# A change to a kernel

A Trainium2 kernel in Tile for eight cores. Each change is traced through the code before it is run; then its result is given, and at the end why.

## The inputs

From the reference program:

~~~python
D_MODEL = 1024
BATCH = 1
SEQ = 2048
DEPTH = 1
N_MIXERS = 2
D_RNN = 1280
LRU_BLOCKS = 16
LRU_BLOCK_W = D_RNN // LRU_BLOCKS
CONV_W = 4
LRU_C = 8.0
N_HEADS = 16
N_KV_HEADS = 4
HEAD_DIM = 64
GROUP = N_HEADS // N_KV_HEADS
WINDOW = 128
ATT_BLOCK = WINDOW
Q_DIM = N_HEADS * HEAD_DIM
KV_DIM = N_KV_HEADS * HEAD_DIM
QKV_DIM = Q_DIM + 2 * KV_DIM
N_GROUPS = 4
EXPERTS_PER_GROUP = 8
N_EXPERTS = N_GROUPS * EXPERTS_PER_GROUP
TOP_K = 2
D_EXPERT = 512
MOE_BLOCK = 128
ALPHA = (2 * DEPTH) ** 0.25
BETA = (8 * DEPTH) ** -0.25
LN_EPS = 1e-5
N_REC_LAYERS = (DEPTH + N_MIXERS - 1) // N_MIXERS
N_ATT_LAYERS = DEPTH // N_MIXERS
kernel_name = 'hybrid_rglru_swa_sink_alibi_hmoe'
~~~

The reference program's inputs, by name, type and shape, before any split over the cores:

~~~text
x: bfloat16 [1, 2048, 1024]
rec_w_in: bfloat16 [1, 1024, 2560]
rec_conv_w: bfloat16 [1, 4, 1280]
rec_conv_b: bfloat16 [1, 1280]
rec_w_r: bfloat16 [1, 16, 80, 80]
rec_b_r: bfloat16 [1, 1280]
rec_w_i: bfloat16 [1, 16, 80, 80]
rec_b_i: bfloat16 [1, 1280]
rec_lambda: bfloat16 [1, 1280]
rec_w_out: bfloat16 [1, 1280, 1024]
att_w_qkv: bfloat16 [0, 1024, 1536]
att_sinks: bfloat16 [0, 16]
att_w_o: bfloat16 [0, 1024, 1024]
moe_w_group: bfloat16 [1, 1024, 4]
moe_b_group: bfloat16 [1, 4]
moe_w_expert: bfloat16 [1, 1024, 32]
moe_b_expert: bfloat16 [1, 32]
moe_w1: bfloat16 [1, 32, 1024, 512]
moe_w3: bfloat16 [1, 32, 1024, 512]
moe_w2: bfloat16 [1, 32, 512, 1024]
ln_g: bfloat16 [1, 2, 1024]
ln_b: bfloat16 [1, 2, 1024]
~~~

## The kernel

This version passes the check below.

~~~python
import concourse.bass as bass
from concourse import mybir
from concourse.masks import make_identity
from concourse.libnrt import PhysicalAddress, get_dma_mask_from_physical, logical_to_physical_core_id
ACT = mybir.ActivationFunctionType
ALU = mybir.AluOpType
AX = mybir.AxisListType
BF = mybir.dt.bfloat16
F32 = mybir.dt.float32
U32 = mybir.dt.uint32
I32 = mybir.dt.int32
RG = [list(range(8))]
ALPHA = 2.0 ** 0.25
AHI = 1.1875
EPS = 1e-5
NM = 10
NK = 8
T = 256
CAP = 224
CORES = ("core_a", "core_b", "hbm")
def input_shard_spec():
    return {}
def kernel(tc, ins, outs):
    nc = tc.nc
    out = outs[0]
    pid = nc.partition_id()
    v, s, g, te = nc.vector, nc.scalar, nc.gpsimd, nc.tensor
    import contextlib
    with contextlib.ExitStack() as ctx:
        E = ctx.enter_context
        dp = E(tc.tile_pool(name="dram", bufs=1, space=bass.MemoryType.DRAM))
        pp = E(tc.tile_pool(name="psum", bufs=8, space=bass.MemoryType.PSUM))
        cp = E(tc.sbuf_pool(name="const", bufs=1))
        wk = E(tc.sbuf_pool(name="work", bufs=2))
        bp = E(tc.sbuf_pool(name="big", bufs=1))
        def B(name, shape, dt, kb, bufs=1):
            return bp.tile(shape, dt, name=name, offset=int(kb * 1024), bufs=bufs)
        def ps(shape, dt=F32):
            return pp.tile(shape, dt, tag="ps", name="ps")
        def after(a, b):
            tc.add_manual_dep(a.ins, b.ins.name, mybir.DependencyInfo(mybir.DependencyClass.Sync, mybir.DependencyReason.DATA), reason="issue order")
        xg = [dp.tile([1024, 1024], BF, name=f"xg{t}") for t in range(2)]
        send = [dp.tile([512, 1024], BF, name=f"send{t}") for t in range(2)]
        x_own = cp.tile([128, 2, 1024], BF, name="x_own")
        x1 = cp.tile([128, 2, 1024], BF, name="x1")
        idn = cp.tile([128, 128], BF, name="idn")
        tri = cp.tile([128, 128], BF, name="tri")
        trm = cp.tile([128, 128], BF, name="trm")
        ones = cp.tile([128, 128], BF, name="ones")
        wr = cp.tile([128, NK, 36], BF, name="wr")
        brow = cp.tile([1, 36], BF, name="brow")
        prm = cp.tile([128, 80], F32, name="prm")
        p1 = tc.sbuf_pool(name="p1", bufs=1)
        P1 = p1.__enter__()
        winx = B("winx", [128, NK, 1280], BF, 0)
        wing = B("wing", [128, NK, 1280], BF, 20)
        w1 = [B(f"w1_{e}", [128, NK, 512], BF, 40 + 8 * e) for e in range(4)]
        wout = B("wout", [128, NM, 1024], BF, 72)
        bd = B("bd", [128, 2, NM, 384], BF, 92)
        wri = B("wri", [80, 2, 16, 80], BF, 117)
        dg = B("dg", [128, 4, NM, 128], BF, 107)
        xh = B("xh", [3, 1024], BF, 141)
        praw = P1.tile([96, 128], BF, name="praw")
        warm = cp.tile([128, 512], BF, name="warm")
        v.memset(warm[:], 0.0)
        make_identity(nc, idn[:])
        wps = ps([128, 512])
        for i in range(9):
            te.matmul(wps[:], warm[:, 0:128], warm[:], start=True, stop=True)
        xs = ins["x"]
        for t in range(2):
            nc.sync.dma_start(out=x_own[:, t], in_=xs[0, bass.ds(pid * T + t * 128, 128), :])
        hoff = (pid * T + 2045) % 2048
        nc.scalar.dma_start(out=praw[0:40, :], in_=ins["rec_conv_w"][0].rearrange("k (m p) -> (k m) p", p=128))
        nc.scalar.dma_start(out=praw[40:50, :], in_=ins["rec_conv_b"][0].rearrange("(m p) -> m p", p=128))
        nc.scalar.dma_start(out=praw[50:60, :], in_=ins["rec_lambda"][0].rearrange("(m p) -> m p", p=128))
        nc.scalar.dma_start(out=xh[:], in_=xs[0, bass.ds(hoff, 3), :])
        wsrc = ins["rec_w_in"][0].rearrange("(k p) c -> p k c", p=128)
        nc.sync.dma_start(out=winx[:, :, 0:256], in_=wsrc[:, :, 1280:1536])
        nc.sync.dma_start(out=wri[:, 0], in_=ins["rec_w_r"][0].rearrange("n k j -> k n j"))
        nc.sync.dma_start(out=wri[:, 1], in_=ins["rec_w_i"][0].rearrange("n k j -> k n j"))
        nc.sync.dma_start(out=winx[:, :, 256:640], in_=wsrc[:, :, 1536:1920])
        for i, nm in enumerate(["rec_b_r", "rec_b_i"]):
            nc.scalar.dma_start(out=praw[60 + 10 * i:70 + 10 * i, :], in_=ins[nm][0].rearrange("(m p) -> m p", p=128))
        nc.sync.dma_start(out=winx[:, :, 640:896], in_=wsrc[:, :, 1920:2176])
        nc.sync.dma_start(out=winx[:, :, 896:1280], in_=wsrc[:, :, 2176:2560])
        nc.sync.dma_start(out=wing[:, :, 0:640], in_=wsrc[:, :, 0:640])
        nc.sync.dma_start(out=wing[:, :, 640:1280], in_=wsrc[:, :, 640:1280])
        nc.sync.dma_start(out=wout[:], in_=ins["rec_w_out"][0].rearrange("(m p) c -> p m c", p=128))
        nc.sync.dma_start(out=wr[:, :, 0:4], in_=ins["moe_w_group"][0].rearrange("(k p) c -> p k c", p=128))
        nc.sync.dma_start(out=wr[:, :, 4:36], in_=ins["moe_w_expert"][0].rearrange("(k p) c -> p k c", p=128))
        nc.sync.dma_start(out=brow[:, 0:4], in_=ins["moe_b_group"][0:1, :])
        nc.sync.dma_start(out=brow[:, 4:36], in_=ins["moe_b_expert"][0:1, :])
        w1l = lambda e: nc.sync.dma_start(out=w1[e][:], in_=ins["moe_w1"][0, bass.ds(pid * 4 + e, 1)].rearrange("o (k p) f -> p (o k) f", p=128))
        for e in range(3):
            w1l(e)
        zv = [send[a // 2][(a % 2) * 256:(a % 2) * 256 + 256, :].rearrange("(p t) d -> p (t d)", t=2) for a in range(4)]
        def zero_rows(a, dep=None):
            i = nc.sync.dma_start(out=zv[a].rearrange("p (a b) -> p a b", a=4), in_=warm[:].unsqueeze(1).to_broadcast([128, 4, 512]))
            if dep is not None:
                after(i, dep)
        zero_rows(2)
        zero_rows(3)
        ew = P1.tile([80, 336], BF, name="ew")
        g.memset(ew[:], 0.0)
        g.affine_select(out=ew[:], in_=ew[:], compare_op=ALU.not_equal, fill=1.0, base=128, pattern=[[-1, 336]], channel_multiplier=1)
        t16 = cp.tile([128, 16], F32, name="t16")
        v.memset(t16[:, 0:8], 1.0)
        v.memset(t16[:, 8:16], 0.0)
        m8 = cp.tile([128, 8], F32, name="m8")
        v.tensor_copy(m8[:], t16[:, bass.ds(8 - pid, 8)])
        hm = cp.tile([128, 1], F32, name="hm")
        v.tensor_copy(hm[:], m8[:, 0:1])
        xT = B("xT", [128, NK, T + 3], BF, 122)
        for t in range(2):
            px = ps([128, NK, 128], BF)
            for k in range(NK):
                te.transpose(px[:, k, :], x_own[:, t, k * 128:(k + 1) * 128], idn[:])
            v.tensor_copy(xT[:, :, 3 + t * 128:3 + (t + 1) * 128], px[:])
        pt = ps([128, 60], BF)
        te.transpose(pt[:], praw[0:60, :], idn[0:60, 0:60])
        v.tensor_copy(prm[:, 0:60], pt[:])
        lam = prm[:, 50:60]
        sp1 = P1.tile([128, 10], F32, name="sp1")
        sp2 = P1.tile([128, 10], F32, name="sp2")
        c1h = P1.tile([128, 10], F32, name="c1h")
        c256 = P1.tile([128, 10], F32, name="c256")
        s.activation(sp1[:], lam, ACT.Abs)
        s.activation(sp1[:], sp1[:], ACT.Exp, scale=-1.0)
        s.activation(sp1[:], sp1[:], ACT.Ln, bias=1.0)
        v.tensor_scalar(sp2[:], lam, -1.0, 0.0, ALU.mult, ALU.max)
        v.tensor_add(sp2[:], sp2[:], sp1[:])
        v.tensor_scalar(c1h[:], sp2[:], -4.0, 0.0, ALU.mult, ALU.add)
        v.tensor_scalar(c256[:], sp2[:], -4.0 * T, 0.0, ALU.mult, ALU.add)
        ph = ps([128, NK, 4], BF)
        for k in range(NK):
            te.transpose(ph[:, k, 0:3], xh[:, k * 128:(k + 1) * 128], idn[0:3, 0:3])
        v.tensor_scalar(xT[:, :, 0:3], ph[:, :, 0:3], hm[:], None, ALU.mult)
        cw = lambda k, m: prm[:, k * 10 + m:k * 10 + m + 1]
        cb = lambda m: prm[:, 40 + m:41 + m]
        for lo in range(0, NM, 2):
            g.memset(bd[:, :, lo:lo + 2, :], 0.0)
        xr = B("xr", [128, NM, T + 3], BF, 126.5)
        xc = B("xc", [128, NM, T], BF, 132)
        aa = B("aa", [128, NM, T], F32, 137)
        uu = B("uu", [128, NM, T], F32, 147)
        gx = B("gx", [128, NM, T], BF, 157)
        gt = B("gt", [128, NM, T], BF, 162)
        hh = B("hh", [128, NM, T], BF, 167)
        sr = P1.tile([128, NM], F32, name="sr")
        carry = P1.tile([128, 2, NM], F32, name="carry")
        hbr = P1.tile([128, 20], F32, name="hbr")
        def params():
            pt2 = ps([128, 80], BF)
            te.transpose(pt2[:], praw[0:80, :], idn[0:80, 0:80])
            v.tensor_scalar(hbr[:], pt2[:, 60:80], 0.5, 0.0, ALU.mult, ALU.add)
        def mk_dg(m):
            for k in range(4):
                if k % 2 and m > 1:
                    s.activation(dg[:, k, m, :], idn[:], ACT.Copy, scale=cw(k, m))
                else:
                    v.tensor_scalar(dg[:, k, m, :], idn[:], cw(k, m), None, ALU.mult)
        def mk_bd(mi):
            n0 = (128 * mi) // 80
            n1 = (128 * mi + 127) // 80
            nb = n1 - n0 + 1
            pb = ps([128, 2, nb * 80])
            for n in range(n0, n1 + 1):
                off = 128 - (80 * n - 128 * mi)
                te.matmul(pb[:, :, (n - n0) * 80:(n - n0 + 1) * 80], ew[:, off:off + 128], wri[:, :, n, :], start=True, stop=True)
            c0 = 80 * n0 - 128 * (mi - 1)
            (s.copy if mi % 2 else v.tensor_copy)(bd[:, :, mi, c0:c0 + 80 * nb], pb[:])
        def do_xr(m):
            pr = ps([128, T + 3])
            for k in range(NK):
                te.matmul(pr[:], winx[:, k, m * 128:(m + 1) * 128], xT[:, k, :], start=(k == 0), stop=(k == NK - 1))
            v.tensor_copy(xr[:, m, :], pr[:])
        def do_conv(m):
            pc = ps([128, T])
            for k in range(4):
                te.matmul(pc[:], dg[:, k, m, :], xr[:, m, k:k + T], start=(k == 0), stop=(k == 3))
            v.tensor_scalar(xc[:, m, :], pc[:], cb(m), None, ALU.add)
        def do_gates(m):
            g5 = (m // 5) * 5
            mis = [mi for mi in (m - 1, m, m + 1) if g5 <= mi < g5 + 5]
            pg = ps([128, 2, T])
            for w in range(2):
                for j, mi in enumerate(mis):
                    c0 = 128 * (m - mi + 1)
                    te.matmul(pg[:, w, :], bd[:, w, mi, c0:c0 + 128], xc[:, mi, :], start=(j == 0), stop=(j == len(mis) - 1))
            tr = P1.tile([128, T], F32, name="tr", bufs=2)
            ti = P1.tile([128, T], BF, name="ti", bufs=2)
            s.activation(tr[:], pg[:, 0, :], ACT.Tanh, bias=hbr[:, m:m + 1], scale=0.5, accum_out=sr[:, m:m + 1])
            s.activation(ti[:], pg[:, 1, :], ACT.Tanh, bias=hbr[:, 10 + m:11 + m], scale=0.5)
            s.activation(aa[:, m, :], tr[:], ACT.Exp, bias=c1h[:, m:m + 1], scale=c1h[:, m:m + 1])
            g.tensor_tensor(uu[:, m, :], aa[:, m, :], aa[:, m, :], ALU.mult)
            v.scalar_tensor_tensor(gx[:, m, :], ti[:], 1.0, xc[:, m, :], ALU.add, ALU.mult)
        carried = []
        def do_scan(m):
            (g if m < 5 or m in (6, 8) else v).tensor_tensor(uu[:, m, :], uu[:, m, :], gx[:, m, :], ALU.mult)
            hs = P1.tile([128, T], F32, name="hs", bufs=2)
            v.tensor_tensor_scan(hs[:], aa[:, m, :], uu[:, m, :], 0.0, ALU.mult, ALU.add)
            last = (v if m == 9 else g).tensor_copy(carry[:, 1, m:m + 1], hs[:, T - 1:T])
            carried.append(last)
        sqb = P1.tile([128, 1], F32, name="sqb")
        v.memset(sqb[:], 0.25 * (1.0 + 2.0 ** -22))
        def do_sqrt(lo, hi):
            s.activation(uu[:, lo:hi, :], uu[:, lo:hi, :], ACT.Sqrt, scale=-0.25, bias=sqb[:])
            for m in range(lo, hi):
                do_scan(m)
        man = tc.manual_schedule(engines={mybir.EngineType.PE, mybir.EngineType.Activation})
        man.__enter__()
        mk_dg(0)
        mk_dg(1)
        for m in range(NM + 3):
            if m in (2, 4):
                for mi in range(5):
                    mk_bd(mi + (5 if m == 4 else 0))
            if m < NM:
                do_xr(m)
            if m + 2 < NM:
                mk_dg(m + 2)
            if m == 1:
                params()
            if 0 <= m - 1 < NM:
                do_conv(m - 1)
            if 0 <= m - 3 < NM:
                do_gates(m - 3)
            if m - 3 == 4:
                do_sqrt(0, 5)
        at = P1.tile([128, NM], F32, name="at")
        v.tensor_mul(at[:], sr[:], c1h[:])
        v.tensor_add(at[:], at[:], c256[:])
        s.activation(carry[:, 0, :], at[:], ACT.Exp)
        do_sqrt(5, 8)
        do_sqrt(8, 10)
        call = B("call", [128, 8, 2 * NM], F32, 117)
        with tc.collective(replica_groups=RG, shared_outs=[call[:]], sems=1) as cc:
            inc = cc.remote_dma_broadcast_einops(call[:], carry[:].rearrange("p a m -> p (a m)"), remote_sem=cc.sems[0], repeat="R p f -> S p R f")
            cc.wait_inc(cc.sems[0], inc, acquire=[call[:]])
        for m in range(NM):
            pq = ps([128, T])
            for k in range(NK):
                te.matmul(pq[:], wing[:, k, m * 128:(m + 1) * 128], xT[:, k, :][:, 3:T + 3], start=(k == 0), stop=(k == NK - 1))
            s.activation(gt[:, m, :], pq[:], ACT.Gelu_apprx_tanh)
        man.__exit__(None, None, None)
        g.memset(ones[:], 1.0)
        g.memset(tri[:], 0.0)
        g.affine_select(out=tri[:], in_=tri[:], compare_op=ALU.is_ge, fill=1.0, base=0, pattern=[[-1, 128]], channel_multiplier=1)
        g.tensor_scalar(trm[:], tri[:], -1.0, None, ALU.add)
        it8 = cp.tile([128, 8], F32, name="it8")
        g.iota(it8[:], pattern=[[1, 8]], base=0, channel_multiplier=0, allow_small_or_imprecise_dtypes=True)
        thr8 = cp.tile([128, 8], F32, name="thr8")
        g.iota(thr8[:], pattern=[[4, 8]], base=0, channel_multiplier=0, allow_small_or_imprecise_dtypes=True)
        idA = cp.tile([128, 2, 128], BF, name="idA")
        v.tensor_scalar(idA[:, 0, :], idn[:], AHI, None, ALU.mult)
        v.tensor_scalar(idA[:, 1, :], idn[:], ALPHA - AHI, None, ALU.mult)
        vc = cp.tile([128, 4, 2, 16], BF, name="vc")
        g.iota(vc[:, :, 0, :], pattern=[[0, 4], [0, 16]], base=0, channel_multiplier=1, allow_small_or_imprecise_dtypes=True)
        g.iota(vc[:, :, 1, :].rearrange("p j (c k) -> p j c k", k=2), pattern=[[0, 4], [1, 8], [0, 2]], base=0, channel_multiplier=0, allow_small_or_imprecise_dtypes=True)
        vo = cp.tile([128, 8, 2], BF, name="vo")
        g.iota(vo[:], pattern=[[1, 8], [0, 2]], base=-8, channel_multiplier=0, allow_small_or_imprecise_dtypes=True)
        nm8 = cp.tile([128, 8], F32, name="nm8")
        v.tensor_scalar(nm8[:], m8[:], -1.0, 1.0, ALU.mult, ALU.add)
        pj = cp.tile([128, 4], F32, name="pj")
        v.tensor_scalar(pj[:], it8[:, 0:4], 0.0, None, ALU.add)
        v.scalar_tensor_tensor(pj[:], it8[:, bass.ds(pid, 1)].to_broadcast([128, 4]), 4.0, pj[:], ALU.mult, ALU.add)
        scm = cp.tile([128, 4, 8], F32, name="scm")
        g.memset(scm[:], 1.0)
        g.memset(scm[:, :, 0:1], 0.0)
        gb0 = B("gb0", [128, 2, 1024], BF, 100)
        for i, nm in enumerate(["ln_g", "ln_b"]):
            nc.sync.dma_start(out=gb0[:, i, :], in_=ins[nm][0, 0].partition_broadcast(128))
        w3 = [B(f"w3_{e}", [128, NK, 512], BF, 8 * e) for e in range(4)]
        w3src = lambda e: ins["moe_w3"][0, bass.ds(pid * 4 + e, 1)].rearrange("o (k p) f -> p (o k) f", p=128)
        ca = P1.tile([128, NM, 8], F32, name="ca")
        ch = P1.tile([128, NM, 8], F32, name="ch")
        co = P1.tile([128, NM, 8], F32, name="co")
        cv = call[:].rearrange("p r (a m) -> p a m r", a=2)
        m8b = m8[:].unsqueeze(1).to_broadcast([128, NM, 8])
        nm8b = nm8[:].unsqueeze(1).to_broadcast([128, NM, 8])
        got = v.tensor_tensor(ca[:], cv[:, 0], m8b, ALU.mult)
        after(w1l(3), carried[-1])
        for e in range(3):
            after(nc.sync.dma_start(out=w3[e][:], in_=w3src(e)), carried[-1])
        v.tensor_tensor(ca[:], ca[:], nm8b, ALU.add)
        v.memset(ca[:, :, 0:1], 0.0)
        v.tensor_tensor(ch[:], cv[:, 1], m8b, ALU.mult)
        v.tensor_tensor_scan(co[:].rearrange("p m r -> p (m r)"), ca[:].rearrange("p m r -> p (m r)"), ch[:].rearrange("p m r -> p (m r)"), 0.0, ALU.mult, ALU.add)
        def layer_norm(zs, tmp, dst, gb):
            st = wk.tile([128, 2, 6], F32, name="st")
            mv = wk.tile([128, 2], F32, name="mv")
            rs = wk.tile([128, 1], F32, name="rs")
            for h in range(2):
                v.bn_stats(st[:, h, :], zs[h][:])
            v.bn_aggr(mv[:], st[:])
            v.tensor_scalar(rs[:], mv[:, 1:2], EPS, None, ALU.add)
            s.activation(rs[:], rs[:], ACT.Sqrt)
            for h in range(2):
                hs_ = slice(h * 512, (h + 1) * 512)
                v.scalar_tensor_tensor(tmp[:, hs_], zs[h][:], mv[:, 0:1], gb[:, 0, hs_], ALU.subtract, ALU.mult)
                if h == 0:
                    v.reciprocal(rs[:], rs[:])
                end = v.scalar_tensor_tensor(dst[:, hs_], tmp[:, hs_], rs[:], gb[:, 1, hs_], ALU.mult, ALU.add)
            return end
        def residual(src):
            zs = [ps([128, 512]) for _ in range(2)]
            for h in range(2):
                for w in range(2):
                    te.matmul(zs[h][:], idA[:, w, :], src[:, h * 512:(h + 1) * 512], start=(w == 0), stop=False)
            return zs
        z1 = [B(f"z1_{t}", [128, 1024], F32, 92 + 4 * t) for t in range(2)]
        x1T = [B(f"x1T{t}", [128, NK, 128], BF, 163 + 2 * t) for t in range(2)]
        it128 = cp.tile([128, 128, 16], BF, name="it128")
        g.iota(it128[:], pattern=[[1, 128], [0, 16]], base=1, channel_multiplier=0, allow_small_or_imprecise_dtypes=True)
        inf = [cp.tile([128, 8, 2], F32, name=f"inf{t}") for t in range(2)]
        info = [cp.tile([128, 2], F32, name=f"info{t}") for t in range(2)]
        gate = cp.tile([128, 2, 2], F32, name="gate")
        P2box = []
        rts, sl, sx, mk_at, x1T_at = [[None] * 2 for _ in range(5)]
        def router(t):
            px = ps([128, NK, 128], BF)
            for k in range(NK):
                te.transpose(px[:, k, :], x1[:, t, k * 128:(k + 1) * 128], idn[:])
            s.copy(x1T[t][:, 0:4, :], px[:, 0:4, :])
            x1T_at[t] = v.tensor_copy(x1T[t][:, 4:8, :], px[:, 4:8, :])
            yield
            pl = ps([128, 36])
            te.matmul(pl[:], ones[0:1, :], brow[:], start=True, stop=False)
            for k in range(NK):
                te.matmul(pl[:], x1T[t][:, k, :], wr[:, k, :], start=False, stop=(k == NK - 1))
            lg = wk.tile([128, 8], F32, name="lg")
            gm = wk.tile([128, 8], F32, name="gm")
            gi = wk.tile([128, 8], U32, name="gi")
            gf = wk.tile([128, 1], F32, name="gf")
            pen = wk.tile([128, 4], F32, name="pen")
            le = wk.tile([128, 4, 8], F32, name="le")
            lef = le[:].rearrange("p a b -> p (a b)")
            em = wk.tile([128, 8], F32, name="em")
            ei = wk.tile([128, 8], U32, name="ei")
            g.memset(lg[:], -3.0e38)
            v.tensor_copy(lg[:, 0:4], pl[:, 0:4])
            v.max(out=gm[:], in_=lg[:])
            v.max_index(out=gi[:], in_max=gm[:], in_values=lg[:])
            v.tensor_copy(gf[:], gi[:, 0:1])
            v.tensor_scalar(pen[:], it8[:, 0:4], gf[:], -3.0e38, ALU.not_equal, ALU.mult)
            v.tensor_tensor(le[:], pl[:, 4:36].rearrange("p (a b) -> p a b", a=4), pen[:].unsqueeze(2).to_broadcast([128, 4, 8]), ALU.add)
            v.max(out=em[:], in_=lef)
            v.max_index(out=ei[:], in_max=em[:], in_values=lef)
            v.tensor_copy(info[t][:], ei[:, 0:2])
            rts[t] = (lg, gm, em)
            yield
        def gates(t, lg, gm, em):
            gs = wk.tile([128, 1], F32, name="gs")
            ge = wk.tile([128, 4], F32, name="ge")
            d = wk.tile([128, 2], F32, name="d")
            e2 = wk.tile([128, 1], F32, name="e2")
            dn = wk.tile([128, 1], F32, name="dn")
            v.tensor_scalar(d[:, 0:1], gm[:, 0:1], -1.0, None, ALU.mult)
            v.tensor_sub(d[:, 1:2], em[:, 1:2], em[:, 0:1])
            after(s.activation(ge[:], lg[:, 0:4], ACT.Exp, bias=d[:, 0:1], accum_out=gs[:]), silu_at[-1])
            after(s.activation(e2[:], d[:, 1:2], ACT.Exp), silu_at[-1])
            v.scalar_tensor_tensor(dn[:], e2[:], 1.0, gs[:], ALU.add, ALU.mult)
            v.reciprocal(gate[:, t, 0:1], dn[:])
            v.tensor_mul(gate[:, t, 1:2], gate[:, t, 0:1], e2[:])
        def to_slots(vals, ohl):
            acc = ps([128, 8])
            vf = vals[:].rearrange("p j f c -> p (j f) c")
            for i in range(16):
                te.matmul(acc[:], ohl[:, :, i], vf[:, :, i], start=(i == 0), stop=(i == 15))
            return acc[:].rearrange("p (j f) -> p j f", j=4)
        def slots(t):
            P2 = P2box[0]
            Mk = P2.tile([128, 4, 16], BF, name=f"Mk{t}")
            mk_i = v.tensor_tensor(Mk[:], inf[t][:].rearrange("p r k -> p (r k)").unsqueeze(1).to_broadcast([128, 4, 16]), pj[:].unsqueeze(2).to_broadcast([128, 4, 16]), ALU.is_equal)
            Mkv = Mk[:].rearrange("p j (c k) -> p k j c", k=2)
            M = P2.tile([128, 4, 8], BF, name=f"M{t}")
            v.tensor_tensor(M[:], Mkv[:, 0], Mkv[:, 1], ALU.add)
            Mf = M[:].rearrange("p j c -> p (j c)")
            cum = P2.tile([128, 32], BF, name=f"cum{t}")
            v.tensor_tensor_scan(cum[:], scm[:].rearrange("p j c -> p (j c)"), Mf, 0.0, ALU.mult, ALU.add)
            pos = ps([128, 4, 8])
            posf = pos[:].rearrange("p j c -> p (j c)")
            te.matmul(posf, trm[:], Mf, start=True, stop=False)
            te.matmul(posf, ones[:], cum[:], start=False, stop=True)
            mk_at[t] = mk_i
            yield
            MkV = P2.tile([128, 4, 2, 16], BF, name=f"MkV{t}")
            for f in range(2):
                v.tensor_tensor(MkV[:, :, f, :], Mk[:], vc[:, :, f, :], ALU.mult)
            pk4 = P2.tile([128, 4, 8, 2], F32, name=f"pk4{t}")
            for k in range(2):
                v.scalar_tensor_tensor(pk4[:, :, :, k], pos[:], 1.0, Mkv[:, k], ALU.add, ALU.mult)
            pk = P2.tile([128, 16], F32, name=f"pk{t}")
            v.tensor_reduce(pk[:], pk4[:].rearrange("p j c k -> p (c k) j"), AX.X, ALU.add)
            lane = P2.tile([128, 16], BF, name=f"lane{t}")
            v.tensor_scalar(lane[:], pk[:], 200.0, None, ALU.min)
            ohl = B(f"ohl{t}", [128, 128, 16], BF, 92 + 4 * t)
            for a in range(2):
                cs = slice(8 * a, 8 * a + 8)
                v.tensor_tensor(ohl[:, :, cs], it128[:, :, cs], lane[:, cs].unsqueeze(1).to_broadcast([128, 128, 8]), ALU.is_equal)
            yield
            pidx = to_slots(MkV, ohl)
            gidf = P2.tile([128, 4], F32, name=f"gidf{t}")
            gidx = P2.tile([128, 4], U32, name=f"gidx{t}")
            v.tensor_copy(gidf[:], pidx[:, :, 0])
            v.scalar_tensor_tensor(gidx[:], pidx[:, :, 1], 128.0, gidf[:], ALU.mult, ALU.add)
            sl[t] = (Mk, M, ohl, gidx)
            yield
        def return_rows(t, Mk, M, ohl):
            P2 = P2box[0]
            Mkv = Mk[:].rearrange("p j (c k) -> p k j c", k=2)
            MT2 = P2.tile([128, 2, 8], BF, name=f"MT2{t}")
            MT = P2.tile([128, 8], BF, name=f"MT{t}")
            v.tensor_tensor(MT2[:], M[:, 0:2, :], M[:, 2:4, :], ALU.add)
            v.tensor_tensor(MT[:], MT2[:, 0, :], MT2[:, 1, :], ALU.add)
            poh = ps([128, 8])
            te.matmul(poh[:], tri[:], MT[:], start=True, stop=True)
            V0 = P2.tile([128, 8], F32, name=f"V0{t}")
            v.tensor_reduce(V0[:], Mkv[:, 0].rearrange("p j c -> p c j"), AX.X, ALU.add)
            MkW = P2.tile([128, 4, 2, 16], BF, name=f"MkW{t}")
            v.tensor_tensor(MkW[:, :, 0, :], Mk[:], vo[:].rearrange("p r k -> p (r k)").unsqueeze(1).to_broadcast([128, 4, 16]), ALU.mult)
            pof = P2.tile([128, 8, 2], F32, name=f"pof{t}")
            v.tensor_copy(pof[:, :, 0], poh[:])
            v.tensor_tensor(pof[:, :, 1], poh[:], V0[:], ALU.add)
            pofv = pof[:].rearrange("p c k -> p (c k)")
            ovf = P2.tile([128, 16], F32, name=f"ovf{t}")
            v.tensor_scalar(ovf[:], pofv, 64.0, 4096.0, ALU.is_ge, ALU.mult)
            pob = P2.tile([128, 16], BF, name=f"pob{t}")
            v.tensor_tensor(pob[:], pofv, ovf[:], ALU.max)
            v.tensor_tensor(MkW[:, :, 1, :], Mk[:], pob[:].unsqueeze(1).to_broadcast([128, 4, 16]), ALU.mult)
            yield
            psx = to_slots(MkW, ohl)
            sif = P2.tile([128, 2, 4], F32, name=f"sif{t}")
            v.tensor_scalar(sif[:, 0], psx[:, :, 0], 8.0, 64.0, ALU.add, ALU.mult)
            v.tensor_copy(sif[:, 1], psx[:, :, 1])
            sidx = P2.tile([128, 4], U32, name=f"sidx{t}")
            v.tensor_tensor(sidx[:], sif[:, 0], sif[:, 1], ALU.add)
            sx[t] = sidx
            yield
        xq = [[B(f"xq{t}{e}", [128, 1024], BF, 72 + 8 * t + 2 * e) for e in range(4)] for t in range(2)]
        xTg = [[B(f"xTg{t}{e}", [128, NK, 128], BF, 139 + 8 * t + 2 * e) for e in range(4)] for t in range(2)]
        hT = [[B(f"hT{t}{e}", [128, 4, 128], BF, 155 + 4 * t + e) for e in range(4)] for t in range(2)]
        w2 = [B(f"w2_{e}", [128, 4, 1024], BF, 107 + 8 * e) for e in range(4)]
        w2src = lambda e: ins["moe_w2"][0, bass.ds(pid * 4 + e, 1)].rearrange("o (k p) f -> p (o k) f", p=128)
        def w2_load(e, dep):
            after(nc.sync.dma_start(out=w2[e][:], in_=w2src(e)), dep)
        def gather(t, gidx):
            for e in range(4):
                i = g.indirect_dma_start(out=xq[t][e][:], out_offset=None, in_=xg[t][:], in_offset=bass.IndirectOffsetOnAxis(ap=gidx[:, e:e + 1], axis=0))
            return i
        def turn(t, e):
            px = ps([128, NK, 128], BF)
            for k in range(NK):
                te.transpose(px[:, k, :], xq[t][e][:, k * 128:(k + 1) * 128], idn[:])
            s.copy(xTg[t][e][:, 0:4, :], px[:, 0:4, :])
            v.tensor_copy(xTg[t][e][:, 4:8, :], px[:, 4:8, :])
        def up(t, e, a=0, z=4):
            for mt in range(a, z):
                p13 = ps([128, 2, 128])
                for w, ww in enumerate((w1, w3)):
                    for k in range(NK):
                        te.matmul(p13[:, w, :], ww[e][:, k, mt * 128:(mt + 1) * 128], xTg[t][e][:, k, :], start=(k == 0), stop=(k == NK - 1))
                sg = P2box[0].tile([128, 128], F32, name="sg", bufs=2)
                silu_at.append(s.activation(sg[:], p13[:, 0, :], ACT.Silu))
                v.tensor_tensor(hT[t][e][:, mt, :], sg[:], p13[:, 1, :], ALU.mult)
        sc, silu_at = [[], []], []
        def down(t, e, sidx):
            yq = P2box[0].tile([128, 1024], BF, name="yq", bufs=3)
            for h in range(2):
                py = ps([128, 512])
                for kt in range(4):
                    te.matmul(py[:], hT[t][e][:, kt, :], w2[e][:, kt, h * 512:(h + 1) * 512], start=(kt == 0), stop=(kt == 3))
                (v.tensor_copy if h else s.copy)(yq[:, h * 512:(h + 1) * 512], py[:])
            i = g.indirect_dma_start(out=send[t][:], out_offset=bass.IndirectOffsetOnAxis(ap=sidx[:, e:e + 1], axis=0), in_=yq[:], in_offset=None, bounds_check=511, oob_is_err=False)
            for o in sc[t]:
                tc.declare_no_dep(i.ins, o.ins, reason="the slots of a core have distinct return rows")
            sc[t].append(i)
        W = [B(f"W{t}", [128, 4, 128], BF, 163 + 2 * t) for t in range(2)]
        itr = B("itr", [128, 4, 8, 16], F32, 167)
        rcv = [B(f"rcv{t}", [128, 4, 1024], BF, 72 + 8 * t) for t in range(2)]
        fin = [B(f"fin{t}", [128, 1024], BF, 88 + 2 * t) for t in range(2)]
        def owner_rows(t):
            P2 = P2box[0]
            ge9 = P2.tile([128, 2, 9], F32, name=f"ge9{t}")
            D8 = P2.tile([128, 2, 8], F32, name=f"D8{t}")
            ec = P2.tile([128, 2], F32, name=f"ec{t}")
            v.memset(ge9[:], 0.0)
            v.tensor_tensor(ge9[:, :, 0:8], info[t][:].unsqueeze(2).to_broadcast([128, 2, 8]), thr8[:].unsqueeze(1).to_broadcast([128, 2, 8]), ALU.is_ge)
            v.tensor_tensor(D8[:], ge9[:, :, 0:8], ge9[:, :, 1:9], ALU.subtract)
            v.tensor_reduce(ec[:], ge9[:, :, 1:8], AX.X, ALU.add)
            Db = P2.tile([128, 8], BF, name=f"Db{t}")
            v.tensor_tensor(Db[:], D8[:, 0], D8[:, 1], ALU.add)
            po8 = ps([128, 8])
            te.matmul(po8[:], tri[:], Db[:], start=True, stop=True)
            pw = P2.tile([128, 2, 8], F32, name=f"pw{t}")
            v.tensor_tensor(pw[:], D8[:], po8[:].unsqueeze(1).to_broadcast([128, 2, 8]), ALU.mult)
            opos = P2.tile([128, 2], F32, name=f"opos{t}")
            v.tensor_reduce(opos[:], pw[:], AX.X, ALU.add)
            same = P2.tile([128, 1], F32, name=f"same{t}")
            v.tensor_tensor(same[:], ec[:, 0:1], ec[:, 1:2], ALU.is_equal)
            v.tensor_tensor(opos[:, 1:2], opos[:, 1:2], same[:], ALU.add)
            oo2 = P2.tile([128, 2], F32, name=f"oo2{t}")
            v.tensor_scalar(oo2[:], opos[:], 64.0, 8192.0, ALU.is_ge, ALU.mult)
            v.tensor_tensor(opos[:], opos[:], oo2[:], ALU.add)
            v.scalar_tensor_tensor(opos[:], ec[:], 64.0, opos[:], ALU.mult, ALU.add)
            itf = itr[:].rearrange("p q r c -> p (q r c)")
            wa = B(f"wa{t}", [128, 512], BF, 104 + t)
            wb = B(f"wb{t}", [128, 512], BF, 106)
            v.tensor_scalar(wa[:], itf, opos[:, 0:1], gate[:, t, 0:1], ALU.is_equal, ALU.mult)
            v.tensor_scalar(wb[:], itf, opos[:, 1:2], gate[:, t, 1:2], ALU.is_equal, ALU.mult)
            v.tensor_tensor(wa[:], wa[:], wb[:], ALU.add)
            return wa
        def owner_turn(t, wa):
            px = ps([128, 4, 128], BF)
            for c in range(4):
                te.transpose(px[:, c, :], wa[:, c * 128:(c + 1) * 128], idn[:])
            v.tensor_copy(W[t][:], px[:])
        def give_back(t):
            with tc.collective(replica_groups=RG, shared_outs=[rcv[t][:]], sems=1, stream=f"y{t}") as cc:
                inc = cc.remote_dma_broadcast_einops(rcv[t][:].rearrange("p q d -> p (q d)"), send[t][:].rearrange("(s q) d -> s (q d)", q=4), remote_sem=cc.sems[0], rearrange="R (S p) f -> S (R p) f")
                cc.wait_inc(cc.sems[0], inc, acquire=[rcv[t][:]])
        def combine(t):
            zs = residual(x1[:, t, :])
            for h in range(2):
                for c in range(4):
                    te.matmul(zs[h][:], W[t][:, c, :], rcv[t][:, c, h * 512:(h + 1) * 512], start=False, stop=(c == 3))
            z2 = B(f"z2{t}", [128, 1024], F32, 92 + 4 * t)
            layer_norm(zs, z2, fin[t], gb1)
        allo = [B(f"allo{t}", [128, 8, 1024], BF, 40 + 16 * t) for t in range(2)]
        ov = out[0].rearrange("(r t p) d -> t p r d", r=8, t=2)
        def collect(t, parts):
            cw = 1024 // parts
            with tc.collective(replica_groups=RG, shared_outs=[allo[t][:]], sems=parts, stream=f"o{t}") as cc:
                for arm in tc.SwitchCoreId([mybir.EngineType.Pool, mybir.EngineType.SP], n=128):
                    rank = arm.logical % 8
                    node = arm.node_id_4
                    phys = [logical_to_physical_core_id(arm.logical - rank + r, node) for r in range(8)]
                    masks = [get_dma_mask_from_physical(phys[r], phys[0]) for r in range(8)]
                    if rank:
                        pa = PhysicalAddress.from_phys(phys[0], node_id=node)
                        for i in range(parts):
                            cs = slice(i * cw, (i + 1) * cw)
                            cc.remote_dma(allo[t][:, rank, cs], fin[t][:, cs], remote_sem=cc.sems[i], pid=pa.pnc, routing_id=pa.rid, dma_engine_mask=masks[rank])
                    else:
                        cc.wait_entry_barrier(synchronizes=[allo[t][:]])
                        nc.sync.dma_start(out=ov[t, :, 0], in_=fin[t][:])
                        for i in range(parts):
                            cs = slice(i * cw, (i + 1) * cw)
                            cc.wait_inc(cc.sems[i], sum(bin(m).count("1") for m in masks[1:]), acquire=[allo[t][:, :, cs]])
                            nc.sync.dma_start(out=ov[t, :, 1:8, cs], in_=allo[t][:, 1:8, cs])
        pI = cp.tile([128, 2, 16], I32, name="pI")
        cI = cp.tile([128, 24], F32, name="cI")
        grp = cp.tile([128, 24], BF, name="grp")
        it32 = cp.tile([128, 32], F32, name="it32")
        g.iota(it32[:], pattern=[[1, 32]], base=0, channel_multiplier=0, allow_small_or_imprecise_dtypes=True)
        g.iota(pI[:], pattern=[[0, 2], [0, 16]], base=0, channel_multiplier=1)
        g.iota(cI[:, 0:8], pattern=[[16, 8]], base=0, channel_multiplier=0, allow_small_or_imprecise_dtypes=True)
        g.iota(cI[:, 8:24], pattern=[[64, 2], [2, 8]], base=0, channel_multiplier=0, allow_small_or_imprecise_dtypes=True)
        v.tensor_scalar(pI[:, 0, :], pI[:, 0, :], 0x70, None, ALU.bitwise_and)
        v.tensor_scalar(pI[:, 1, :], pI[:, 1, :], 0x4E, None, ALU.bitwise_and)
        v.tensor_tensor(grp[:, 0:8], pI[:, 0, 0:8], cI[:, 0:8], ALU.is_equal)
        v.tensor_tensor(grp[:, 8:24], pI[:, 1, :], cI[:, 8:24], ALU.is_equal)
        v.tensor_scalar(grp[:, 0:8], grp[:, 0:8], 0.5, None, ALU.mult)
        oh = [B(f"oh{t}", [128, 32, 16], BF, 100 + t) for t in range(2)]
        def one_hot(t):
            v.tensor_tensor(oh[t][:], inf[t][:].rearrange("p r k -> p (r k)").unsqueeze(1).to_broadcast([128, 32, 16]), it32[:].unsqueeze(2).to_broadcast([128, 32, 16]), ALU.is_equal)
        def surplus():
            P2 = P2box[0]
            pc = ps([128, 8])
            for t in range(2):
                of = oh[t][:].rearrange("p e c -> p (e c)")
                for c in range(4):
                    te.matmul(pc[:, 4 * t + c:4 * t + c + 1], of[:, c * 128:(c + 1) * 128], ones[:, 0:1], start=True, stop=True)
            nt = P2.tile([128, 8], BF, name="nt")
            v.tensor_copy(nt[:], pc[:])
            pg = ps([8, 24])
            te.matmul(pg[:], nt[:], grp[:], start=True, stop=True)
            mx = P2.tile([8, 1], F32, name="mx")
            v.tensor_reduce(mx[:], pg[:], AX.X, ALU.max)
            ex = P2.tile([8, 1], BF, name="ex")
            v.tensor_scalar(ex[:], mx[:], 64.0, None, ALU.is_gt)
            pf = ps([1, 1])
            te.matmul(pf[:], ex[:], ones[0:8, 0:1], start=True, stop=True)
            fl = P2.tile([1, 1], I32, name="fl")
            v.tensor_copy(fl[:], pf[:])
            return fl
        def every_expert(fl):
            with tc.If(nc.values_load(fl[0:1, 0:1], min_val=0, max_val=8) > 0):
                acc = B("acc", [128, 2, 1024], F32, 92)
                cnt = B("cnt", [128, 1], F32, 76)
                v.memset(acc[:], 0.0)
                v.memset(cnt[:], 0.0)
                with tc.For_i(0, 32, 1) as e:
                    wd = [B(f"wd{i}", [128, NK, 512], BF, 139 + 8 * i) for i in range(2)]
                    wd2 = B("wd2", [128, 4, 1024], BF, 155)
                    for w, nm in zip(wd, ("moe_w1", "moe_w3")):
                        nc.sync.dma_start(out=w[:], in_=ins[nm][0, bass.ds(e, 1)].rearrange("o (k p) f -> p (o k) f", p=128))
                    nc.sync.dma_start(out=wd2[:], in_=ins["moe_w2"][0, bass.ds(e, 1)].rearrange("o (k p) f -> p (o k) f", p=128))
                    hit = B("hit", [128, 2, 2], F32, 77)
                    ge = B("ge", [128, 2], F32, 78)
                    for t in range(2):
                        v.scalar_tensor_tensor(hit[:, t, :], info[t][:], cnt[:], gate[:, t, :], ALU.is_equal, ALU.mult)
                    v.tensor_reduce(ge[:], hit[:], AX.X, ALU.add)
                    for t in range(2):
                        hd = B(f"hd{t}", [128, 4, 128], BF, 72 + t)
                        for mt in range(4):
                            p13 = ps([128, 2, 128])
                            for w in range(2):
                                for k in range(NK):
                                    te.matmul(p13[:, w, :], wd[w][:, k, mt * 128:(mt + 1) * 128], x1T[t][:, k, :], start=(k == 0), stop=(k == NK - 1))
                            sd = B("sd", [128, 128], F32, 74)
                            s.activation(sd[:], p13[:, 0, :], ACT.Silu)
                            v.tensor_tensor(hd[:, mt, :], sd[:], p13[:, 1, :], ALU.mult)
                        for h in range(2):
                            hs_ = slice(h * 512, (h + 1) * 512)
                            py = ps([128, 512])
                            for kt in range(4):
                                te.matmul(py[:], hd[:, kt, :], wd2[:, kt, hs_], start=(kt == 0), stop=(kt == 3))
                            v.scalar_tensor_tensor(acc[:, t, hs_], py[:], ge[:, t:t + 1], acc[:, t, hs_], ALU.mult, ALU.add)
                    v.tensor_scalar(cnt[:], cnt[:], 1.0, None, ALU.add)
                for t in range(2):
                    v.scalar_tensor_tensor(x1[:, t, :], acc[:, t, :], 1.0 / ALPHA, x1[:, t, :], ALU.mult, ALU.add)
                v.memset(gate[:], 0.0)
        def warm_up(n):
            wp = ps([128, 512])
            for i in range(n):
                te.matmul(wp[:], warm[:, 0:128], warm[:], start=True, stop=True)
        man = tc.manual_schedule(engines={mybir.EngineType.PE, mybir.EngineType.DVE, mybir.EngineType.Pool})
        man.__enter__()
        zs1 = [residual(x_own[:, t, :]) for t in range(2)]
        for t in range(2):
            for m in range(NM):
                if t == 0:
                    v.tensor_tensor_scan(hh[:, m, :], aa[:, m, :], uu[:, m, :], co[:, m, 7:8], ALU.mult, ALU.add)
                    (v if m % 3 == 2 or m == 9 else g).tensor_tensor(hh[:, m, :], hh[:, m, :], gt[:, m, :], ALU.mult)
                for h in range(2):
                    te.matmul(zs1[t][h][:], hh[:, m, t * 128:(t + 1) * 128], wout[:, m, h * 512:(h + 1) * 512], start=False, stop=(m == NM - 1))
        after(nc.sync.dma_start(out=w3[3][:], in_=w3src(3)), layer_norm(zs1[0], z1[0], x1[:, 0, :], gb0))
        with tc.collective(replica_groups=RG, shared_outs=[xg[0][:], xg[1][:], inf[0][:], inf[1][:]], sems=4, stream="x") as cc:
            def send_x(t, a, z):
                return cc.remote_dma_broadcast_einops(xg[t][:, a:z].rearrange("(r p) d -> r p d", r=8), x1[:, t, a:z], remote_sem=cc.sems[2 * t], repeat="R p d -> S R p d")
            def wait_x(t, inc):
                cc.wait_inc(cc.sems[2 * t], inc, acquire=[xg[t][:]])
            def send_info(t):
                return cc.remote_dma_broadcast_einops(inf[t][:].rearrange("p r k -> p (r k)"), info[t][:], remote_sem=cc.sems[2 * t + 1], repeat="R p k -> S p (R k)")
            def wait_info(t, inc):
                cc.wait_inc(cc.sems[2 * t + 1], inc, acquire=[inf[t][:]])
            x_inc = send_x(0, 0, 512)
            for _ in router(0):
                pass
            i_inc = send_info(0)
            x_inc += send_x(0, 512, 1024)
            wait_info(0, i_inc)
            wait_x(0, x_inc)
            p1.__exit__(None, None, None)
            P2box.append(E(tc.sbuf_pool(name="p2", bufs=1, reuse_waits="tile")))
            for _ in slots(0):
                pass
            w2_load(0, mk_at[0])
            gather(0, sl[0][3])
            layer_norm(zs1[1], z1[1], x1[:, 1, :], gb0)
            x_inc = send_x(1, 0, 1024)
            warm_up(8)
            man.__exit__(None, None, None)
            man = tc.manual_schedule(engines={mybir.EngineType.PE, mybir.EngineType.Pool, mybir.EngineType.DVE, mybir.EngineType.Activation})
            man.__enter__()
            turn(0, 0)
            up(0, 0, 0, 2)
            r1 = router(1)
            next(r1)
            turn(0, 1)
            up(0, 0, 2, 3)
            next(r1)
            wait_info(1, send_info(1))
            wait_x(1, x_inc)
            up(0, 0, 3, 4)
            up(0, 1, 0, 1)
            turn(0, 2)
            rr0 = return_rows(0, *sl[0][:3])
            next(rr0)
            up(0, 1, 1, 4)
            next(rr0)
            up(0, 2, 0, 1)
            s1 = slots(1)
            next(s1)
            w2_load(1, mk_at[1])
            for a in range(2):
                zero_rows(a, mk_at[1])
                w2_load(2 + a, mk_at[1])
            for t in range(2):
                one_hot(t)
            turn(0, 3)
            up(0, 2, 1, 4)
            next(s1)
            up(0, 3, 0, 1)
            next(s1)
            gather(1, sl[1][3])
            rr1 = return_rows(1, *sl[1][:3])
            flag = surplus()
            up(0, 3, 1, 3)
            next(rr1)
            up(0, 3, 3, 4)
            next(rr1)
            for t in range(2):
                gates(t, *rts[t])
        gb1 = B("gb1", [128, 2, 1024], BF, 169)
        for i, nm in enumerate(["ln_g", "ln_b"]):
            after(nc.sync.dma_start(out=gb1[:, i, :], in_=ins[nm][0, 1].partition_broadcast(128)), mk_at[1])
        g.iota(itr[:], pattern=[[1, 4], [64, 8], [4, 16]], base=0, channel_multiplier=0, allow_small_or_imprecise_dtypes=True)
        for e in range(4):
            down(0, e, sx[0])
        every_expert(flag)
        give_back(0)
        wa0 = owner_rows(0)
        turn(1, 0)
        turn(1, 1)
        up(1, 0)
        owner_turn(0, wa0)
        up(1, 1)
        turn(1, 2)
        turn(1, 3)
        combine(0)
        up(1, 2)
        wa1 = owner_rows(1)
        up(1, 3)
        collect(0, 1)
        owner_turn(1, wa1)
        for e in range(4):
            down(1, e, sx[1])
        give_back(1)
        warm_up(26)
        combine(1)
        man.__exit__(None, None, None)
        collect(1, 2)
~~~

## The check

Each version is built for the chip and then run in the instruction-level simulator with its race detector on. The run must end, and the outputs must be finite and agree with the reference within bounds. A version can fail by a data race, a semaphore race, a deadlock, NaN or inf, wrong values, a read of memory that it has not written, or a refusal by the build. The simulator fills memory that was never written with NaN and refuses most reads of bytes that still belong to an earlier tile. Tile gives a tile its slot at its first write; tiles of one tag take their slots in the order in which the code first writes them, while other ready work may be reordered; a deadlock over slots is found when the kernel is built.

## Change 1, to the kernel above

~~~diff
--- before.py
+++ after.py
@@ -358,8 +358,8 @@
             dn = wk.tile([128, 1], F32, name="dn")
             v.tensor_scalar(d[:, 0:1], gm[:, 0:1], -1.0, None, ALU.mult)
             v.tensor_sub(d[:, 1:2], em[:, 1:2], em[:, 0:1])
-            after(s.activation(ge[:], lg[:, 0:4], ACT.Exp, bias=d[:, 0:1], accum_out=gs[:]), silu_at[-1])
-            after(s.activation(e2[:], d[:, 1:2], ACT.Exp), silu_at[-1])
+            s.activation(ge[:], lg[:, 0:4], ACT.Exp, bias=d[:, 0:1], accum_out=gs[:])
+            s.activation(e2[:], d[:, 1:2], ACT.Exp)
             v.scalar_tensor_tensor(dn[:], e2[:], 1.0, gs[:], ALU.add, ALU.mult)
             v.reciprocal(gate[:, t, 0:1], dn[:])
             v.tensor_mul(gate[:, t, 1:2], gate[:, t, 0:1], e2[:])
@@ -379,12 +379,12 @@
             Mf = M[:].rearrange("p j c -> p (j c)")
             cum = P2.tile([128, 32], BF, name=f"cum{t}")
             v.tensor_tensor_scan(cum[:], scm[:].rearrange("p j c -> p (j c)"), Mf, 0.0, ALU.mult, ALU.add)
+            mk_at[t] = mk_i
+            yield
             pos = ps([128, 4, 8])
             posf = pos[:].rearrange("p j c -> p (j c)")
             te.matmul(posf, trm[:], Mf, start=True, stop=False)
             te.matmul(posf, ones[:], cum[:], start=False, stop=True)
-            mk_at[t] = mk_i
-            yield
             MkV = P2.tile([128, 4, 2, 16], BF, name=f"MkV{t}")
             for f in range(2):
                 v.tensor_tensor(MkV[:, :, f, :], Mk[:], vc[:, :, f, :], ALU.mult)
@@ -414,12 +414,13 @@
             MT = P2.tile([128, 8], BF, name=f"MT{t}")
             v.tensor_tensor(MT2[:], M[:, 0:2, :], M[:, 2:4, :], ALU.add)
             v.tensor_tensor(MT[:], MT2[:, 0, :], MT2[:, 1, :], ALU.add)
-            poh = ps([128, 8])
-            te.matmul(poh[:], tri[:], MT[:], start=True, stop=True)
             V0 = P2.tile([128, 8], F32, name=f"V0{t}")
             v.tensor_reduce(V0[:], Mkv[:, 0].rearrange("p j c -> p c j"), AX.X, ALU.add)
             MkW = P2.tile([128, 4, 2, 16], BF, name=f"MkW{t}")
             v.tensor_tensor(MkW[:, :, 0, :], Mk[:], vo[:].rearrange("p r k -> p (r k)").unsqueeze(1).to_broadcast([128, 4, 16]), ALU.mult)
+            yield
+            poh = ps([128, 8])
+            te.matmul(poh[:], tri[:], MT[:], start=True, stop=True)
             pof = P2.tile([128, 8, 2], F32, name=f"pof{t}")
             v.tensor_copy(pof[:, :, 0], poh[:])
             v.tensor_tensor(pof[:, :, 1], poh[:], V0[:], ALU.add)
@@ -462,9 +463,9 @@
                     for k in range(NK):
                         te.matmul(p13[:, w, :], ww[e][:, k, mt * 128:(mt + 1) * 128], xTg[t][e][:, k, :], start=(k == 0), stop=(k == NK - 1))
                 sg = P2box[0].tile([128, 128], F32, name="sg", bufs=2)
-                silu_at.append(s.activation(sg[:], p13[:, 0, :], ACT.Silu))
+                s.activation(sg[:], p13[:, 0, :], ACT.Silu)
                 v.tensor_tensor(hT[t][e][:, mt, :], sg[:], p13[:, 1, :], ALU.mult)
-        sc, silu_at = [[], []], []
+        sc = [[], []]
         def down(t, e, sidx):
             yq = P2box[0].tile([128, 1024], BF, name="yq", bufs=3)
             for h in range(2):
@@ -491,14 +492,15 @@
             v.tensor_reduce(ec[:], ge9[:, :, 1:8], AX.X, ALU.add)
             Db = P2.tile([128, 8], BF, name=f"Db{t}")
             v.tensor_tensor(Db[:], D8[:, 0], D8[:, 1], ALU.add)
+            same = P2.tile([128, 1], F32, name=f"same{t}")
+            v.tensor_tensor(same[:], ec[:, 0:1], ec[:, 1:2], ALU.is_equal)
+            yield
             po8 = ps([128, 8])
             te.matmul(po8[:], tri[:], Db[:], start=True, stop=True)
             pw = P2.tile([128, 2, 8], F32, name=f"pw{t}")
             v.tensor_tensor(pw[:], D8[:], po8[:].unsqueeze(1).to_broadcast([128, 2, 8]), ALU.mult)
             opos = P2.tile([128, 2], F32, name=f"opos{t}")
             v.tensor_reduce(opos[:], pw[:], AX.X, ALU.add)
-            same = P2.tile([128, 1], F32, name=f"same{t}")
-            v.tensor_tensor(same[:], ec[:, 0:1], ec[:, 1:2], ALU.is_equal)
             v.tensor_tensor(opos[:, 1:2], opos[:, 1:2], same[:], ALU.add)
             oo2 = P2.tile([128, 2], F32, name=f"oo2{t}")
             v.tensor_scalar(oo2[:], opos[:], 64.0, 8192.0, ALU.is_ge, ALU.mult)
@@ -510,12 +512,12 @@
             v.tensor_scalar(wa[:], itf, opos[:, 0:1], gate[:, t, 0:1], ALU.is_equal, ALU.mult)
             v.tensor_scalar(wb[:], itf, opos[:, 1:2], gate[:, t, 1:2], ALU.is_equal, ALU.mult)
             v.tensor_tensor(wa[:], wa[:], wb[:], ALU.add)
-            return wa
-        def owner_turn(t, wa):
+            yield
             px = ps([128, 4, 128], BF)
             for c in range(4):
                 te.transpose(px[:, c, :], wa[:, c * 128:(c + 1) * 128], idn[:])
             v.tensor_copy(W[t][:], px[:])
+            yield
         def give_back(t):
             with tc.collective(replica_groups=RG, shared_outs=[rcv[t][:]], sems=1, stream=f"y{t}") as cc:
                 inc = cc.remote_dma_broadcast_einops(rcv[t][:].rearrange("p q d -> p (q d)"), send[t][:].rearrange("(s q) d -> s (q d)", q=4), remote_sem=cc.sems[0], rearrange="R (S p) f -> S (R p) f")
@@ -565,6 +567,7 @@
         oh = [B(f"oh{t}", [128, 32, 16], BF, 100 + t) for t in range(2)]
         def one_hot(t):
             v.tensor_tensor(oh[t][:], inf[t][:].rearrange("p r k -> p (r k)").unsqueeze(1).to_broadcast([128, 32, 16]), it32[:].unsqueeze(2).to_broadcast([128, 32, 16]), ALU.is_equal)
+        flag = []
         def surplus():
             P2 = P2box[0]
             pc = ps([128, 8])
@@ -574,17 +577,20 @@
                     te.matmul(pc[:, 4 * t + c:4 * t + c + 1], of[:, c * 128:(c + 1) * 128], ones[:, 0:1], start=True, stop=True)
             nt = P2.tile([128, 8], BF, name="nt")
             v.tensor_copy(nt[:], pc[:])
+            yield
             pg = ps([8, 24])
             te.matmul(pg[:], nt[:], grp[:], start=True, stop=True)
             mx = P2.tile([8, 1], F32, name="mx")
             v.tensor_reduce(mx[:], pg[:], AX.X, ALU.max)
             ex = P2.tile([8, 1], BF, name="ex")
             v.tensor_scalar(ex[:], mx[:], 64.0, None, ALU.is_gt)
+            yield
             pf = ps([1, 1])
             te.matmul(pf[:], ex[:], ones[0:8, 0:1], start=True, stop=True)
             fl = P2.tile([1, 1], I32, name="fl")
             v.tensor_copy(fl[:], pf[:])
-            return fl
+            flag.append(fl)
+            yield
         def every_expert(fl):
             with tc.If(nc.values_load(fl[0:1, 0:1], min_val=0, max_val=8) > 0):
                 acc = B("acc", [128, 2, 1024], F32, 92)
@@ -665,67 +671,81 @@
             man.__exit__(None, None, None)
             man = tc.manual_schedule(engines={mybir.EngineType.PE, mybir.EngineType.Pool, mybir.EngineType.DVE, mybir.EngineType.Activation})
             man.__enter__()
+            U = lambda e, mt, z=None: up(0, e, mt, z or mt + 1)
             turn(0, 0)
-            up(0, 0, 0, 2)
-            r1 = router(1)
+            U(0, 0, 2)
+            r1, rr0, s1, rr1, sur = router(1), return_rows(0, *sl[0][:3]), slots(1), None, surplus()
             next(r1)
             turn(0, 1)
-            up(0, 0, 2, 3)
+            U(0, 2)
             next(r1)
-            wait_info(1, send_info(1))
+            i_inc = send_info(1)
+            wait_info(1, i_inc)
             wait_x(1, x_inc)
-            up(0, 0, 3, 4)
-            up(0, 1, 0, 1)
+            U(0, 3)
+            U(1, 0)
+            next(rr0)
             turn(0, 2)
-            rr0 = return_rows(0, *sl[0][:3])
+            U(1, 1)
             next(rr0)
-            up(0, 1, 1, 4)
-            next(rr0)
-            up(0, 2, 0, 1)
-            s1 = slots(1)
             next(s1)
             w2_load(1, mk_at[1])
             for a in range(2):
                 zero_rows(a, mk_at[1])
                 w2_load(2 + a, mk_at[1])
-            for t in range(2):
-                one_hot(t)
+            U(1, 2)
+            next(s1)
+            U(1, 3)
+            U(2, 0)
+            next(rr0)
             turn(0, 3)
-            up(0, 2, 1, 4)
-            next(s1)
-            up(0, 3, 0, 1)
+            U(2, 1, 3)
             next(s1)
             gather(1, sl[1][3])
             rr1 = return_rows(1, *sl[1][:3])
-            flag = surplus()
-            up(0, 3, 1, 3)
             next(rr1)
-            up(0, 3, 3, 4)
+            U(2, 3)
+            for t in range(2):
+                one_hot(t)
+            U(3, 0)
             next(rr1)
+            U(3, 1)
+            next(sur)
+            U(3, 2)
+            next(sur)
+            next(rr1)
+            U(3, 3)
+            next(sur)
+            own = [owner_rows(t) for t in range(2)]
             for t in range(2):
                 gates(t, *rts[t])
+                next(own[t])
         gb1 = B("gb1", [128, 2, 1024], BF, 169)
         for i, nm in enumerate(["ln_g", "ln_b"]):
             after(nc.sync.dma_start(out=gb1[:, i, :], in_=ins[nm][0, 1].partition_broadcast(128)), mk_at[1])
         g.iota(itr[:], pattern=[[1, 4], [64, 8], [4, 16]], base=0, channel_multiplier=0, allow_small_or_imprecise_dtypes=True)
+        every_expert(flag[0])
         for e in range(4):
             down(0, e, sx[0])
-        every_expert(flag)
+            if e == 2:
+                next(own[0])
         give_back(0)
-        wa0 = owner_rows(0)
         turn(1, 0)
+        up(1, 0, 0, 2)
+        next(own[0])
         turn(1, 1)
-        up(1, 0)
-        owner_turn(0, wa0)
-        up(1, 1)
+        up(1, 0, 2, 4)
+        up(1, 1, 0, 2)
+        next(own[1])
         turn(1, 2)
+        up(1, 1, 2, 4)
         turn(1, 3)
+        up(1, 2, 0, 2)
+        next(own[1])
         combine(0)
-        up(1, 2)
-        wa1 = owner_rows(1)
+        up(1, 2, 2, 4)
         up(1, 3)
         collect(0, 1)
-        owner_turn(1, wa1)
         for e in range(4):
             down(1, e, sx[1])
         give_back(1)
~~~

### Trace

1. Hunks in order.
- `gates`: two `after(..., silu_at[-1])` edges go from the two Exp activations.
- `slots`: the `yield` moves before the `pos` allocation (tag `ps`).
- `return_rows`: `poh` moves behind a new `yield`, giving three yields.
- `up`: `silu_at` is gone.
- `owner_rows`: becomes a generator with three yields; `same` moves earlier; `owner_turn` is folded in.
- `surplus`: becomes a generator with three yields; the result goes to `flag`.
- Main sequence: `up(0, ...)` is cut finer and the generators are advanced between the pieces.
- Tail: `every_expert(flag[0])` moves before the four `down(0, e, sx[0])`. `own[0]` and `own[1]` are advanced among the `down` and `up` calls.

2. `silu_at`. Its uses were the append in `up` and the two index reads in `gates`; all three are removed, so no name dangles. The Exp inputs are `lg` and `d`. `d` is written by `v.tensor_scalar` and `v.tensor_sub` just before, and Tile tracks those reads. The edges only kept the Exps behind the Silus. Activation is now in a manual schedule and the calls to `gates` come after `U(3, 3)`, so the order holds anyway. Closed.

3. Generator `slots(1)`. First `next`: `Mk`, `M`, `cum`, `mk_at[1] = mk_i`; then `w2_load(1, mk_at[1])` reads a set entry. Second `next`: `pos` is written by two matmuls and read into `pk4`, then `ohl1`. Third: `to_slots`, `gidx`, `sl[1]`. `gather(1, sl[1][3])` follows the third. `slots(0)` is run to exhaustion by its `for`. Closed by the count 3 of 3.

4. `return_rows`. `rr0` is built after `sl[0]` is set. Its three `next` calls stand before `turn(0, 2)`, after `U(1, 1)` and after `U(2, 0)`; the last sets `sx[0]`. `rr1` is advanced after `gather(1, ...)`, after `U(3, 0)` and after the second `next(sur)`, setting `sx[1]`. In each segment a `ps` tile is allocated, written and read before the segment ends, so no bank is held across a yield.

5. `surplus`. `next(sur)` comes three times: after `U(3, 1)`, `U(3, 2)` and `U(3, 3)`. `oh[t]` is written by `one_hot` before `U(3, 0)`, hence before the first. `flag.append(fl)` runs in the third, so `flag[0]` exists. `oh` at 100 and 101 KiB lies on `gb0` (100 to 104), whose last read is in `layer_norm(zs1[1], ...)`, earlier on VectorE. Closed.

6. Pieces of `up(0, ...)`. Expert 0: mt 0–1, 2, 3. Expert 1: 0, 1, 2, 3. Expert 2: 0, then `U(2, 1, 3)` gives 1–2, then 3. Expert 3: 0, 1, 2, 3. Each `turn(0, e)` stands before the first piece of its expert. All four `hT[0][e]` are therefore fully written before the `with` block ends.

7. `owner_rows`. First segment for both t reads `info[t]`, written in the routers. `own[0]` second segment is at `e == 2`, reading `itr` (iota earlier) and `gate[:, 0]`. The `v.memset(gate[:], 0.0)` of the conditional must precede that read. With `every_expert` now before the downs, it does. Third segment of `own[0]` writes `W[0]` before `combine(0)`; `own[1]` is advanced twice more, before `combine(1)`. `W[t]` at 163 + 2t lies on `x1T[t]`; the last `x1T` read is in `every_expert`, earlier. Closed; it also suggests why the conditional was moved.

8. What does `every_expert` occupy? Offsets in KiB:
- `acc`: 2·1024·4 = 8192 B, 92 to 100, over `ohl0` and `ohl1` (4 KiB each). Their last reads are in the third segments of `rr0` and `rr1`, before. Free.
- `hd0`, `hd1`, `sd`, `cnt`, `hit`, `ge`: 72 to 79, over `xq[0]`, last read by `turn(0, 3)`. Free.
- `wd0`: 8·512·2 = 8192 B, 139 to 147, over `xTg[0]`, last read by `U(3, 3)`. Free.
- `wd1`: 147 to 155, over `xTg[1]`, first written by `turn(1, ...)`, later. Free.
- `wd2`: 4·1024·2 = 8192 B, 155 to 163.

9. Is anything at 155 to 163 still needed? `hT = [[B(f"hT{t}{e}", [128, 4, 128], BF, 155 + 4 * t + e) ...` puts `hT[0][0..3]` at 155, 156, 157 and 158, each 4·128·2 = 1024 B, so 155 to 159. They were written by `up(0, ...)` (step 6). Their readers are in `down`: `te.matmul(py[:], hT[t][e][:, kt, :], w2[e][...])`, for t = 0, e = 0 to 3. After the change these come after `every_expert(flag[0])`. Before the change they came ahead of it, and `hT` of t = 0 was dead when `wd2` was first written. So the move puts live tiles under `wd2`.

10. How does it play out? `wd2` takes its bytes at its first write, `nc.sync.dma_start(out=wd2[:], ...)`. Those bytes are held by `hT00` to `hT03` until all their accessors are done, and the accessors include the matmuls of `down(0, 0)` to `down(0, 3)`. Those are on TensorE, inside the manual schedule of PE, Pool, DVE and Activation, so they stand in code order behind the body's TensorE matmuls. The body's `py` matmuls read `wd2` and so wait for the DMA. The chain:
- the `wd2` DMA waits for the release of `hT0e`;
- the release waits for the `down(0, e)` matmuls;
- these stand on TensorE behind the matmuls of the conditional's loop;
- those wait for the `wd2` DMA.
The cycle is closed.

11. Does it depend on the branch being taken? The bytes are assigned when the program is scheduled, and a Tile conditional is one discrete unit whose contents cannot be interleaved with instructions outside it. So `down(0, e)` cannot slip in between the body's parts, whatever value `fl` has at run time. Could the build instead let `wd2` overwrite and give a wrong read? The stated rule of a slot at first write, with a release after all accessors, makes the first write wait; it does not let it through.

12. Other places. `give_back(0)` still follows the four downs, and each scatter on `send[0]` precedes it in code. `xTg[1]` and `hT[1]` (159 to 163) are written only after the conditional, so `wd2` is released to them in order. `wa0` and `wa1` at 104 and 105 and `wb` at 106 clash with nothing live. The semaphore increments are unchanged: `i_inc = send_info(1)` is only named before `wait_info`. `collect` is untouched.

13. Weighing. The generator rework closes by count and by order of writes. The one fault is the moved `every_expert`: `wd2` at 155 KiB needs the bytes of `hT[0]`, which `down(0, e)` reads only later. It is there on every schedule and is met while the kernel is being built. The forecast is a slot deadlock found by the build; a read of another tile's bytes is the less likely form.

Verdict before the run: it deadlocks (chance of passing: 4 in 100).

### Result

The version deadlocked.

~~~text
concourse.bass_interp.DeadlockException: Deadlock detected!
Tile allo1_886 (needed by I-2785, InstRemoteDMABroadcastHostgenTriggerAnt from kernel.py::536) is waiting for a slot of tag 'offset=57344 bytes=16384 bufs=1 align_bytes=32' of pool 'big' (bufs=1); live tiles on the bytes of that tag's free slots: w1_2_135, w1_3_136.
Tile wd2_1775 (needed by I-1756, BassTileConditionalBlock from kernel.py::595) is waiting for a slot of tag 'offset=158720 bytes=8192 bufs=1 align_bytes=32' of pool 'big' (bufs=1); live tiles on the bytes of that tag's free slots: hT00_866, hT01_867, hT02_868, hT03_869.
If tiles on the same bytes must be live at the same time, give one of them other bytes, for example with offset= or a larger ring window.
Core 0, ins I-1976, InstMatmult from kernel.py::474 deadlocked waiting for instruction I-1965, InstMatmult from kernel.py::625 to start in instruction I-1976
Core 0, ins I-1976, InstMatmult from kernel.py::474 deadlocked waiting for instruction I-1756, BassTileConditionalBlock from kernel.py::595 to start in instruction I-1976
Core 0, ins I-1977, InstMatmult from kernel.py::474 deadlocked waiting for instruction I-1976, InstMatmult from kernel.py::474 to start in instruction I-1977
Core 0, ins I-1977, InstMatmult from kernel.py::474 deadlocked waiting for instruction I-1965, InstMatmult from kernel.py::625 to start in instruction I-1977
Core 0, ins I-1978, InstMatmult from kernel.py::474 deadlocked waiting for instruction I-1977, InstMatmult from kernel.py::474 to start in instruction I-1978
Core 0, ins I-1980, InstTensorCopy from kernel.py::475 deadlocked waiting for instruction I-1979, InstMatmult from kernel.py::474 to complete in instruction I-1980
Core 0, ins I-1980, InstTensorCopy from kernel.py::475 deadlocked waiting for instruction I-1756, BassTileCon
~~~

## Trying a fix

Steps 9 and 10 found it: wd2_1775 at offset 158720 (155 KiB), needed by conditional I-1756, meets hT00_866 to hT03_869. The repair can supply other bytes: 32 to 40 KiB, free since wing's last read. The conditional then still zeroes gate before own[0] reads it.

~~~diff
--- before.py
+++ after.py
@@ -600,5 +600,5 @@
                 with tc.For_i(0, 32, 1) as e:
                     wd = [B(f"wd{i}", [128, NK, 512], BF, 139 + 8 * i) for i in range(2)]
-                    wd2 = B("wd2", [128, 4, 1024], BF, 155)
+                    wd2 = B("wd2", [128, 4, 1024], BF, 32)
                     for w, nm in zip(wd, ("moe_w1", "moe_w3")):
                         nc.sync.dma_start(out=w[:], in_=ins[nm][0, bass.ds(e, 1)].rearrange("o (k p) f -> p (o k) f", p=128))
~~~

`w3` ends at 32 KiB and `w1` starts at 40, so the 8 KiB of `wd2` fit exactly, over only the dead end of `wing`. The conditional then waits for no later reader, and `hT[0]` survives until the downs. The allo1 line likely follows from the same stall, since `up(1, 2)` and `up(1, 3)` still had to read w1_2 and w1_3. What remains is a second fault in the reordered generators that the build had not reached. Chance of passing: 85 in 100.

The patched version passed the check.

The pass confirms that other bytes for `wd2` are enough: the first fault is cured with no order taken back, and `every_expert` stays ahead of the downs. No second fault showed; the patched version was not run on a chip. What it gives up is 32 to 40 KiB as spare room. Moving the conditional behind the downs, with the `next(own[0])` of `e == 2` behind it, is another place to mend.

## Why change 1 failed

Three rules decide it. The check text gives a tile its slot at its first write, and the release of the earlier tiles on those bytes waits for all of their accessors. An `If` is scheduled as one unit, so no reader outside it can slip in between its parts. The manual schedule keeps TensorE in code order, so the matmuls of the downs cannot go ahead of the whole block either.

Before the change `every_expert(flag)` stood after the downs, so the last readers of `hT[0]` came ahead of the block.

On a chip. The build stops while the instructions are being ordered, so no program exists and nothing reaches a chip.

The trace in hindsight. The forecast was right and by the true cause. Steps 9 and 10 decided it, and step 11 rightly found that the taken branch does not matter.

One phrase is off. Step 10 says "the `wd2` DMA waits for the release"; the message shows that the waiter is I-1756, `BassTileConditionalBlock`, the whole conditional. Step 11 already treats it as one unit.

The result settles step 11's doubt whether the build might let `wd2` overwrite: the first write waits. The trace did not foresee the `allo1` line. It was a consequence of the same stall: with only `wd2` moved, the patched version passed.

Step 4 says that in each segment a `ps` tile is allocated; after the change the first segment of `return_rows` allocates none, as `poh` stands behind its first `yield`. Its conclusion that no bank is held across a yield stands.

Step 12 says that `wd2` is released to `xTg[1]` and `hT[1]`. Only `hT[1]`, at 159 to 163 KiB, lies on `wd2`; `xTg[1]`, at 147 to 155 KiB, lies on `wd[1]`.

To carry over. When a conditional block is moved across other calls, list every fixed-offset tile it first writes, and check that no reader of an earlier tile on those bytes is held behind the block, by a manual schedule's code order or by a dependence.
